# A change to a kernel

A Trainium2 kernel in raw Bass. Each change is traced through the code before it is run; then its result is given, and at the end why.

## The inputs

From the reference program:

~~~python
D_MODEL = 1024
BATCH = 1
SEQ = 256
DEPTH = 2
HEAD_DIM = 64
ROPE_DIM = HEAD_DIM // 4
ROPE_THETA = 500000.0
NORM_EPS = 1e-6
Q_BLOCK = 128
A_HEADS = D_MODEL // 128
A_WIDTH = A_HEADS * HEAD_DIM
A_PATTERNS = ((128, 1), (512, 4), (2048, 16))
B_WIDTH = D_MODEL - A_WIDTH
B_GROUP = 16
B_GROUPS = B_WIDTH // B_GROUP
B_STATE = 64
DT_MIN = 1e-3
DT_MAX = 1e-1
C_HEADS = D_MODEL // HEAD_DIM
C_NOPE = HEAD_DIM - ROPE_DIM
C_VDIM = HEAD_DIM
C_LATENT = D_MODEL // 4
IDX_HEADS = 8
IDX_DIM = 64
TOPK_MAX = 256
C_SPLITS = (C_HEADS * ROPE_DIM, C_HEADS * C_NOPE, C_LATENT, ROPE_DIM, IDX_HEADS * IDX_DIM, IDX_DIM)
C_IN = sum(C_SPLITS) + IDX_HEADS
FF_DENSE = ((8 * D_MODEL // 3 + 127) // 128) * 128
N_EXPERTS = 8
TOP_K_EXPERTS = 2
FF_EXPERT = 7 * D_MODEL // 2
kernel_name = 'hybrid_dilated_s5_dsa_moe_adaln'
~~~

The reference program's inputs, by name, type and shape:

~~~text
x: float32 [1, 256, 1024]
c: float32 [1, 1024]
w_ada: float32 [2, 1024, 6144]
b_ada: float32 [2, 6144]
g_mix: float32 [2, 1024]
g_ffn: float32 [2, 1024]
g_final: float32 [1024]
e_w_in: float32 [1, 1024, 2048]
e_w_out: float32 [1, 1024, 1024]
s5_a_re: float32 [1, 32, 64]
s5_a_im: float32 [1, 32, 64]
s5_log_dt: float32 [1, 32]
s5_b_re: float32 [1, 32, 64, 16]
s5_b_im: float32 [1, 32, 64, 16]
s5_c_re: float32 [1, 32, 16, 64]
s5_c_im: float32 [1, 32, 16, 64]
s5_d: float32 [1, 32, 16]
s5_w_glu: float32 [1, 512, 512]
s5_b_glu: float32 [1, 512]
ff_w_gate: float32 [1, 1024, 2816]
ff_w_up: float32 [1, 1024, 2816]
ff_w_down: float32 [1, 2816, 1024]
o_w_in: float32 [1, 1024, 1880]
o_w_out: float32 [1, 1024, 1024]
mla_g_kv: float32 [1, 256]
mla_w_uk: float32 [1, 256, 16, 48]
mla_w_uv: float32 [1, 256, 16, 64]
moe_w_router: float32 [1, 1024, 8]
moe_b_router: float32 [1, 8]
moe_w_gate: float32 [1, 8, 1024, 3584]
moe_w_up: float32 [1, 8, 1024, 3584]
moe_w_down: float32 [1, 8, 3584, 1024]
~~~

## The kernel

This version passes the check below. Parts that the changes do not touch are left out, as marked.

~~~python
import numpy as np
from contextlib import ExitStack
import concourse.bass as bass
from concourse import mybir
F32 = mybir.dt.float32
F32R = mybir.dt.float32r
U32 = mybir.dt.uint32
I32 = mybir.dt.int32
ALU = mybir.AluOpType
ACT = mybir.ActivationFunctionType
AX = mybir.AxisListType
P = 128
D = 1024
S = 256
NT = S // P
KD = D // P
# ... lines 17 to 34 left out
E = 8
FE = 3584
MB = FE // 512
SLOT = 4096
CHUNK, NB = 1024, 4
NCI = 4
# ... lines 41 to 54 left out
C_IOTA = 3 * P
C_CNT = C_IOTA + S
C_NEG = C_CNT + KW
# ... lines 58 to 65 left out
def constants():
# ... lines 67 to 72 left out
    for t in range(NT):
# ... lines 74 to 76 left out
        c[:, C_CNT + a:C_CNT + b] = n
# ... lines 78 to 88 left out
class Places:
    def __init__(self, nc, base, size):
        self.nc, self.base, self.size = nc, base, size
    def at(self, name, offset, shape, dt=F32):
        assert offset + int(np.prod(shape[1:])) <= self.size, name
        return self.nc.alloc_sbuf_tensor_at(name, shape, dt, offset=self.base + 4 * offset)
class Steps:
    def __init__(self, eng, sem):
        self.eng, self.sem, self.n = eng, sem, 0
        self.reg, self.per, self.at = None, 0, 0
# ... lines 99 to 107 left out
    def enter(self, reg, first, per):
        self.reg, self.per, self.at = reg, per, self.n
        self.n -= first * per
    def leave(self, first, turns):
        assert self.n + first * self.per == self.at + self.per, (self.n, self.at, self.per)
        self.n = self.at + turns * self.per
        self.reg = None
def trunk(nc, A, out):
    ctx = ExitStack()
    with ctx:
        def sb(name, shape, dt=F32):
# ... lines 119 to 126 stand in the diff
        g_col = sb("g_col", [P, 4, KD])
        bias_rows = sb("bias_rows", [P, P])
        mod_a = sb("mod_a", [P, 2, KD])
        mod_b = sb("mod_b", [P, 2, KD])
        stat = sb("stat", [P, 32])
# ... lines 132 to 138 left out
        job_tab = sb("job_tab", [P, 3 * E], I32)
        AT_UT, AT_ADA, AT_WIDE, AT_WORK = 0, KD * S, KD * S + 6 * D, KD * S + 6 * D + 2 * SLOT
        WORK = 9600
        base = (nc.sbuf_base + 31) // 32 * 32
        arena = sb("arena", [P, AT_WORK + WORK])
        at = Places(nc, base, AT_WORK + WORK).at
        uT = at("uT", AT_UT, [P, KD, S])
        ada = at("ada", AT_ADA, [P, 6 * D])
        phase_buf = at("phase_buf", AT_WIDE, [P, 2, SLOT])
        work = at("work", AT_WORK, [P, WORK])
        ring_more = at("ring_more", AT_UT, [P, NS1 - NS0, SLOT])
        w_hi = at("w_hi", AT_WIDE, [P, NB, CHUNK], F32R)
        w_lo = at("w_lo", AT_WIDE + NB * CHUNK, [P, NB, CHUNK], F32R)
        ps = [ctx.enter_context(nc.psum_tensor(f"ps{i}", [P, 512], F32)) for i in range(8)]
# ... lines 153 to 158 left out
        def cos(t, heads):
            return cst[:, C_COS + t * HALF:C_COS + (t + 1) * HALF].unsqueeze(1).broadcast_to([P, heads, HALF])
        def sin(t, heads):
            return cst[:, C_SIN + t * HALF:C_SIN + (t + 1) * HALF].unsqueeze(1).broadcast_to([P, heads, HALF])
        class Region:
            def __init__(self, buf, size, at=0):
                self.buf, self.size, self.at = buf, size, at
            def take(self, *shape):
                n = int(np.prod(shape))
                a = self.buf[:, self.at:self.at + n]
                self.at += n
                assert self.at <= self.size, self.at
                if len(shape) == 1:
                    return a
                names = "abcd"[:len(shape)]
                return a.rearrange(f"p ({' '.join(names)}) -> p {' '.join(names)}",
                                   **{x: s for x, s in zip(names, shape)})
# ... lines 176 to 178 left out
        hn = W0.take(NT, D)
        qk_tok = hn
# ... lines 181 to 190 left out
        WA = Region(ada, 6 * D)
# ... lines 192 to 231 left out
        late_in = sem("late_in")
# ... lines 233 to 236 left out
        hi_ready, lo_ready, chunk_done = sem("hi_ready"), sem("lo_ready"), sem("chunk_done")
# ... lines 238 to 242 left out
        h_ready = sem("h_ready")
        rms_ready = sem("rms_ready")
        hn_ready = sem("hn_ready")
        hnT_done = sem("hnT_done")
# ... lines 247 to 277 left out
        experts_done = sem("experts_done")
        selT_ready = sem("selT_ready")
        y_sb_ready = sem("y_sb_ready")
        scatter_done = sem("scatter_done")
        scatter_added = sem("scatter_added")
# ... lines 283 to 288 stand in the diff
        AT_X = AT_WORK + W1.at
        kcat = W1.take(NT, C_HEADS, HD)
        ckvT = W1.take(2, S)
        qiT = W1.take(4, S)
        kiT = W1.take(S)
        score = W1.take(KW)
        assert W1.at >= NT * D + 2 * KD * S
        x_hi = at("x_hi", AT_X, [P, KD, S], F32R)
        x_lo = at("x_lo", AT_X + KD * S, [P, KD, S], F32R)
# ... lines 298 to 305 left out
        WA1 = Region(ada, 6 * D)
        qT1 = WA1.take(8, S)
        kT1 = WA1.take(8, S)
        v1 = WA1.take(NT, D)
        W2 = Region(work, WORK, NT * D + 2 * KD * S)
        mid = W2.take(NT, FW)
        AT_M = AT_WORK + W2.at
        mT_hi = at("mT_hi", AT_M, [P, NT, 3, P], F32R)
        mT_lo = at("mT_lo", AT_M + NT * 3 * P, [P, NT, 3, P], F32R)
        W2.take(2 * NT * 3 * P)
        W3 = Region(work, WORK, NT * D)
        e_hi = at("e_hi", AT_WORK + W3.at, [P, KD, P], F32R)
        e_lo = at("e_lo", AT_WORK + W3.at + KD * P, [P, KD, P], F32R)
        W3.take(2 * KD * P)
        eT_hi = at("eT_hi", AT_WORK + W3.at, [P, 2, 4, P], F32R)
        eT_lo = at("eT_lo", AT_WORK + W3.at + 2 * 4 * P, [P, 2, 4, P], F32R)
        W3.take(2 * 2 * 4 * P)
# ... lines 323 to 329 stand in the diff
        cur = W3.take(NT, 2)
        lg = W3.take(NT, E)
        top = W3.take(NT, E)
        rt = W3.take(NT, 48)
        possel = W3.take(NT, E + 1)
# ... lines 335 to 340 stand in the diff
        fills = [0] * NS1
        users = {"weights": 0, "ada": 0, "split": 0}
        last = [None] * NS1
        def slot_ap(s):
            return ring[:, s, :] if s < NS0 else ring_more[:, s - NS0, :]
# ... lines 346 to 362 left out
        def ada_item(layer, sec, half):
            a = sec * D + half * 512
            got = item(w_ada[layer, :, a:a + 512], KD, 512, "ada")
            ada_items.append((got, (layer * 6 + sec) * KD + half * 4))
        def e_in_item(i):
            return item(A["e_w_in"][0, :, i * 512:(i + 1) * 512], KD, 512, "weights")
# ... lines 369 to 374 left out
        glu_w = item(A["s5_w_glu"][0], 4, 512, "weights")
        e_out = [item(A["e_w_out"][0, :, i * 512:(i + 1) * 512], KD, 512, "weights") for i in range(2)]
        def ff_pieces(kind, b, slot):
            if kind in ("gate", "up"):
                return [(block_ap(slot, KD, FW), kp(A["ff_w_" + kind][0])[:, :, bass.ds(b * FW, FW)])]
            dst = block_ap(slot, 3, D)
            rows = A["ff_w_down"][0, bass.ds(b * FW, FW), :]
# ... lines 382 to 384 left out
        ff_slot = {k: (n_item[0] + j) % NS0 for j, k in enumerate(("gate", "up", "down"))}
# ... lines 386 to 396 left out
        ff_chunk = {k: NCI * j for j, k in enumerate(FFK)}
# ... lines 398 to 421 left out
        moe_c0 = users["split"]
# ... lines 423 to 427 left out
        NI = len(moe_items)
        assert NI % NS1 == 0
        PER = NI // NS1
        CE = NCI * NI
# ... lines 432 to 488 left out
        def _(sp):
            def load(entry):
                slot, pieces, before = entry
                if before is not None:
                    sp.wait_ge(used[before[0]], before[1])
                for dst, src in pieces:
                    sp.dma_start(dst, src).then_inc(fill[slot], 16)
            def small(name, src):
                at_, n = rows_at[name]
                sp.dma_start(vec_rows[at_:at_ + n, :], src.rearrange("o (k p) -> (o k) p", p=P)).then_inc(rows_in, 16)
            flat = lambda ap: ap.rearrange("o a b -> o (a b)")
            small("c", A["c"])
            small("a_re", flat(A["s5_a_re"]))
            small("a_im", flat(A["s5_a_im"]))
            sp.dma_start(bias_rows[0:BROWS, :], A["b_ada"].rearrange("l (k p) -> (l k) p", p=P)).then_inc(bias_in, 16)
            for e in static_before:
                load(e)
            def ff_load(k, b):
                for dst, src in ff_pieces(k, b - 1 if k == "down" else b, ff_slot[k]):
                    sp.dma_start(dst, src).then_inc(fill[ff_slot[k]], 16)
            for k in FFK:
                sp.wait_ge(used[ff_last1[k][0]], ff_last1[k][1])
                ff_load(k, 1)
            with sp.Fori(0, FB - 2) as i:
                for k in FFK:
                    sp.wait_ge(lo_ready, i * CB + (ff_chunks1 + ff_chunk[k] + NCI))
# ... lines 515 to 517 left out
            def moe_load(m, e):
                kind, b = moe_items[m]
                s = m % NS1
                if kind == "down":
                    src = A["moe_w_down"][0, bass.ds(e, 1), b * 512:(b + 1) * 512, :]
                    sp.dma_start(block_ap(s, 4, D), src.rearrange("e (k p) n -> p (e k) n", p=P)).then_inc(fill[s], 16)
                else:
                    src = A["moe_w_" + kind][0, bass.ds(e, 1), :, b * 512:(b + 1) * 512]
                    sp.dma_start(block_ap(s, KD, 512), src.rearrange("e (k p) n -> p (e k) n", p=P)).then_inc(fill[s], 16)
            for m in moe_order:
                sp.wait_ge(used[moe_last0[m][0]], moe_last0[m][1])
                moe_load(m, 0)
            sp.wait_ge(router_done, 1)
            for m in range(NS0, NS1):
                moe_load(m, 0)
            def moe_wait(m, e):
                sp.wait_ge(lo_ready, e * CE + (moe_c0 + NCI * (m - NS1 + 1)))
            with sp.Fori(0, E - 1) as e:
                for m in range(NS1, NI):
                    moe_wait(m, e)
                    moe_load(m, e)
                for m in range(NS1):
                    moe_wait(NI + m, e)
                    moe_load(m, e + 1)
            for m in range(NS1, NI):
# ... lines 543 to 549 stand in the diff
                        job = sp.value_load(job_tab[0:1, bass.ds(e + E, 1)], min_val=E, max_val=2 * E)
# ... lines 551 to 556 stand in the diff
        @block.gpsimd
        def _(pool):
            step = Steps(pool, pool_steps)
            par = lambda i: s5_p[:, i, :]
            def mul(o, a, b):
# ... lines 562 to 566 left out
            def sub(o, a, b):
                step.wait()
                return step(nc.gpsimd.tensor_tensor(o, a, b, ALU.subtract))
# ... lines 570 to 572 left out
            with nc.allow_non_contiguous_dma(reason="small parameters"):
                pool.dma_start(w_r[:, :, :], A["moe_w_router"][0].rearrange("(k p) e -> p k e", p=P)).then_inc(late_in, 16)
                pool.dma_start(b_r[:, :], A["moe_b_router"].broadcast_to([P, E])).then_inc(late_in, 16)
            with nc.allow_non_contiguous_dma(reason="small parameters"):
                for i, n in enumerate(("re", "im")):
                    pool.dma_start(c_in[:, i, :, :], A["s5_c_" + n].rearrange("o (t g) c p -> (g c) (o t) p", t=4)).then_inc(s5_in, 16)
                for i, n in enumerate(("re", "im")):
                    pool.dma_start(b_in[:, i, :, :], A["s5_b_" + n].rearrange("o (j g) p c -> (g p) (o j) c", g=2)).then_inc(s5_in, 16)
# ... lines 581 to 618 left out
            for n in range(NSMALL):
                m = 1 << n
                er = powers[:, n, 0, :].unsqueeze(2).broadcast_to([P, NCH, m])
                ei = powers[:, n, 1, :].unsqueeze(2).broadcast_to([P, NCH, m])
# ... lines 623 to 644 left out
            f = lambda i: par(i).unsqueeze(2).broadcast_to([P, NCH, C_S5])
            for i, (x, y, op) in enumerate(((0, 1, ALU.subtract), (1, 0, ALU.add))):
# ... lines 647 to 651 left out
            for j in range(NCH):
# ... lines 653 to 655 left out
                z = zbuf[:, j % 2]
                o = post[:, j % 2]
                if j == 0:
                    pool.wait_ge(phase_ready, 1)
                    pool.wait_ge(qkT_done, 4)
# ... lines 661 to 668 stand in the diff
            pending = [False]
            def release(w):
                if pending[0]:
                    w.then_inc(weights_used, 1)
                    pending[0] = False
            def mm3(o, xh, xl, wh, wl, start, stop):
                mm(o, xh, wh, start=start, stop=False)
                mm(o, xh, wl, start=False, stop=False)
                return mm(o, xl, wh, start=False, stop=stop)
# ... lines 678 to 680 left out
            def s5_transposes():
                pe.wait_ge(s5_pads, 8)
                pe.wait_ge(mod_ready, 1)
                for i, bank in enumerate((5, 6, 7, 4)):
                    pad = (b_pad, c_pad)[i // 2]
                    for t in range(4):
                        w = tr(ps[bank][:, t * P:(t + 1) * P], pad[:, i % 2, t, :])
                    w.then_inc(s5_padT, 1)
            def matvec(i, bank):
                (ap, got), row = ada_items[i]
                arrived(got)
                for k in range(KD):
                    j = 32 * (k % 4)
                    w = mm(ps[bank][j:j + 32, :], c_col[:, k:k + 1].broadcast_to([P, 32]), ap[:, k, :],
# ... lines 695 to 697 left out
                for q in range(4):
                    w = mm(ps[bank][0:32, q * P:(q + 1) * P], ident[0:BROWS, row + q:row + q + 1].broadcast_to([BROWS, 32]),
                           bias_rows[0:BROWS, :], start=False, stop=q == 3, tile_position=(0, 0))
                w.then_inc(ada_done, 1)
            def columns_of(i, part, bank, c):
                pe.wait_ge(part_ready, i + 1)
                for q in range(4):
                    w = mm(ps[bank][:, c + q:c + q + 1], part[:, q * P:(q + 1) * P], sel_col, start=True, stop=True)
                return w
            def gate_of(i, part, bank):
                pe.wait_ge(part_ready, i + 1)
                mm(ps[bank][:, :], sel_col.broadcast_to([P, P]), part, start=True, stop=True).then_inc(mod_summed, 1)
            def norm(n):
                for t in range(NT):
                    pe.wait_ge(hn_ready, NT * n + t + 1)
                    for k in range(KD):
                        c = (k % 2) * S + t * P
                        w = tr(ps[k // 2][:, c:c + P], hn[:, t, k * P:(k + 1) * P])
                        if t == 0 and k == 0:
                            release(w)
                        if t == NT - 1 and k % 2:
                            w.then_inc(hnT_done, 1)
            def arrived(got):
                pe.wait_ge(fill[got[0]], got[1])
            def project(w_item, n, banks, xT, waits=(), last_sem=None):
                ap, got = w_item
                arrived(got)
                for t in range(NT):
                    if waits:
                        pe.wait_ge(*waits[t])
                    for k in range(KD):
                        w = mm(ps[banks[t]][:, 0:n], xT[:, k, t * P:(t + 1) * P], ap[:, k, 0:n],
# ... lines 730 to 752 left out
            def weigh(n, v, hh, cat0):
# ... lines 754 to 763 left out
                mm(o[r, P:2 * P], v[:, 1, hc], p_[:, 2 * P:3 * P], start=False, stop=True).then_inc(o_done, 1)
# ... lines 765 to 869 left out
            def chunk_mm(q, c, outs, xh, xl, ks, rhs, n, first, final, signal=True):
                pe.wait_ge(lo_ready, q + 1)
# ... lines 872 to 892 left out
            def ff_down(q, u0, first, final):
                pe.wait_ge(midT_ready, u0 + 2)
                for c in range(NCI):
                    i = min(c, 2)
                    n = FT[i][1]
                    pe.wait_ge(lo_ready, q + c + 1)
# ... lines 899 to 926 left out
            pe.wait_ge(h_ready, 8)
# ... lines 928 to 976 left out
            for i in range(IH):
# ... lines 978 to 980 left out
                for t in range(NT):
                    w = mm(ps[i % 2][:, KOFF[t]:KOFF[t] + KEYS[t]], qiT[r, i // 2, t * P:(t + 1) * P], kiT[r, 0:KEYS[t]],
# ... lines 983 to 985 left out
            for i, src in enumerate((q_tok, kcat)):
# ... lines 987 to 1031 left out
            pe.wait_ge(late_in, 16 * 2)
            for t in range(NT):
                for k in range(KD):
                    w = mm(ps[4][:, t * E:(t + 1) * E], uT[:, k, t * P:(t + 1) * P], w_r[:, k, :],
# ... lines 1036 to 1040 left out
            mm(ps[5][:, 0:E], tri, member(0), start=True, stop=True)
            mm(ps[5][:, E:2 * E], tri, member(1), start=True, stop=False)
            mm(ps[5][:, E:2 * E], ones, member(0), start=False, stop=True)
            mm(ps[5][:, 2 * E:3 * E], ones, member(0), start=True, stop=False)
            mm(ps[5][:, 2 * E:3 * E], ones, member(1), start=False, stop=True).then_inc(pos_done, 1)
            def gather(g):
# ... lines 1047 to 1059 stand in the diff
            UF = FB * NT
            def expert(job, g, gather_next):
                def unit(b):
                    return job * MB + (UF + b)
                def chunks(kind, b):
                    return job * CE + (moe_c0 + NCI * moe_at[kind, b])
                def project(kind, b, bank):
                    for c in range(NCI):
                        chunk_mm(chunks(kind, b) + c, c, [ps[bank][:, :]], eh, el, (2 * c, 2 * c + 1), halves(512), 512,
# ... lines 1069 to 1074 left out
                def down(b, cs=range(NCI)):
                    pe.wait_ge(midT_ready, unit(b) + 1)
                    for c in cs:
                        pe.wait_ge(lo_ready, chunks("down", b) + (c + 1))
                        for half in range(2):
                            n = slice(half * 512, (half + 1) * 512)
# ... lines 1081 to 1104 left out
                down(MB - 2, (0, 1))
                transposes(MB - 1)
                down(MB - 2, (2, 3))
                down(MB - 1)
            def scatter(t, banks):
# ... lines 1110 to 1115 stand in the diff
            pe.wait_ge(tables_ready, 1)
            n_over = pe.value_load(job_tab[0:1, 2 * E:2 * E + 1], min_val=0, max_val=E)
            with pe.If(n_over > 0):
                with pe.Fori(0, E) as e:
                    n_e = pe.value_load(job_tab[0:1, bass.ds(e, 1)], min_val=0, max_val=S)
                    with pe.If(n_e > OVER):
                        job = pe.value_load(job_tab[0:1, bass.ds(e + E, 1)], min_val=E, max_val=2 * E)
# ... lines 1123 to 1125 left out
            pe.wait_ge(selT_ready, n_over + (E + 1))
            pe.wait_ge(y_sb_ready, n_over * 2 + (E * 2 + 2))
# ... lines 1128 to 1130 left out
        def _(act):
# ... lines 1132 to 1137 left out
            act.dma_start(ident, A["consts"][:, C_ID:C_ID + P]).then_inc(ident_in, 16)
            small("g_mix", A["g_mix"].rearrange("l (o d) -> o (l d)", o=1))
            small("g_ffn", A["g_ffn"].rearrange("l (o d) -> o (l d)", o=1))
            small("g_kv", A["mla_g_kv"])
            small("d", A["s5_d"].rearrange("o g c -> o (g c)"))
            small("b_glu", A["s5_b_glu"])
            act.dma_start(log_dt, A["s5_log_dt"].broadcast_to([P, G_S5])).then_inc(dt_in, 16)
            act.dma_start(h[:, :, :], x_tok).then_inc(x_in, 16)
            act.dma_start(cst[:, P:], A["consts"][:, P:]).then_inc(consts_in, 16)
# ... lines 1147 to 1149 left out
            fn(s5_p[:, LR:LI + 1, :], turned("a_re", 2 * NCH).rearrange("p (a j) -> p a j", a=2), ACT.Copy)
            fn(g_col[:, :, :], turned("g_mix", 4 * KD).rearrange("p (a k) -> p a k", a=4), ACT.Copy)
            fn(g_kv[:, :], turned("g_kv"), ACT.Copy)
            fn(s5_d[:, :], turned("d"), ACT.Copy)
            fn(s5_bg[:, :], turned("b_glu"), ACT.Copy, scale=0.5).then_inc(cols_ready, 1)
            act.wait_ge(dt_in, 16)
            for g in range(2):
                rows_g = slice(g * P_S5, (g + 1) * P_S5)
# ... lines 1158 to 1164 left out
            def pads():
                act.wait_ge(s5_in, 16 * 4)
                act.wait_ge(consts_in, 16)
                for i in range(2):
                    for g in range(2):
                        fn(c_pad[:, i, :, g * P_S5:(g + 1) * P_S5], c_in[:, i, :, :], ACT.Copy,
                           scale=cst[:, C_HM + g:C_HM + g + 1]).then_inc(s5_pads, 1)
                for i in range(2):
                    act.wait_ge(bbar_ready, i + 1)
                    for g in range(2):
                        rows_g = slice(g * P_S5, (g + 1) * P_S5)
                        fn(b_pad[rows_g, i, :, :].rearrange("p t (j x) -> p (t j) x", x=2 * C_S5)[:, :, g * C_S5:(g + 1) * C_S5],
                           b_bar[rows_g, i, :, :], ACT.Copy).then_inc(s5_pads, 1)
            def s5_weights():
                for i, (dst, scale) in enumerate(((s5_bT[:, 0], 1.0), (s5_bT[:, 1], 1.0), (s5_cT[:, 0], 1.0),
                                                  (s5_cT[:, 1], -1.0), (s5_cT[:, 2], -1.0))):
                    bank = ps[(5, 6, 7, 7, 4)[i]]
                    act.wait_ge(s5_padT, (1, 2, 3, 3, 4)[i])
                    fn(dst, bank[:, :].rearrange("p (t q) -> p t q", t=4), ACT.Copy, scale=scale).then_inc(s5_wT_ready, 1)
            def part_out(i, part, bank, summed=0):
# ... lines 1185 to 1187 left out
                fn(part, ps[bank][:, :], ACT.Copy).then_inc(part_ready, 1)
            def gate_out(row, half, bank, summed):
                act.wait_ge(mod_summed, summed)
                fn(gate_row[:, row, half * 512:(half + 1) * 512], ps[bank][:, :], ACT.Copy).then_inc(gate_ready, 1)
            def rms(src, junk, width, n):
# ... lines 1193 to 1196 left out
                fn(stat[:, 2:4], stat[:, 0:2], ACT.Sqrt, bias=eps[:, 0:1], scale=1.0 / width).then_inc(rms_ready, 1)
            def norm_stats(n):
                if n == 0:
                    act.wait_ge(x_in, 16)
                elif n < 4:
                    act.wait_ge(h_ready, 4 * n)
# ... lines 1203 to 1206 left out
            def norm_out(n):
                m = n % 2
                act.wait_ge(mod_ready, n + 1)
                for k in (0, 1, 4, 5):
                    act.wait_ge(hnT_done, 4 * n + k // 2 + 1)
                    fn(uT[:, k, :], ps[k // 2][:, (k % 2) * S:(k % 2 + 1) * S], ACT.Identity, scale=mod_a[:, m, k:k + 1],
                       bias=mod_b[:, m, k:k + 1]).then_inc(uT_ready, 1)
            def norm_hi(n):
                for k in range(KD):
                    act.wait_ge(uT_ready, KD * n + k + 1)
                    fn(x_hi[:, k, :], uT[:, k, :], ACT.Copy).then_inc(x_hi_ready, 1)
            def high(q, c, src, n=P):
# ... lines 1219 to 1221 left out
                fn(w, src, ACT.Copy).then_inc(hi_ready, 1)
# ... lines 1223 to 1241 left out
            def head_out(n, dst, pair):
                act.wait_ge(o_done, n + 1)
                fn(dst[:, pair, :], ps[4 + pair % 2][:, 0:S], ACT.Copy).then_inc(cat_ready, 1)
            def probsT_out(n):
# ... lines 1246 to 1248 left out
                fn(pT[:, n % 2, :], ps[2 + n % 2][:, 0:KW], ACT.Copy).then_inc(pT_ready, 1)
# ... lines 1250 to 1254 left out
            for i in range(4):
                act.wait_ge(proj_done, i + 1)
                t, a = i % 2, (i // 2) * 512
                fn(heads(qk_tok[:, t, a:a + 512], 8)[:, :, ROPE:], heads(ps[i][:, :], 8)[:, :, ROPE:],
                   ACT.Copy).then_inc(nope_done, 1)
            s5_weights()
            for t in range(NT):
                act.wait_ge(proj_done, 5 + t)
                fn(v_tok[:, t, :], ps[4 + t][:, :], ACT.Copy).then_inc(vs_ready, 1)
            for i in range(2):
                act.wait_ge(proj_done, 7 + i)
                fn(s_inT[:, 2 * i:2 * i + 2, :], ps[6 + i][:, :].rearrange("p (c s) -> p c s", c=2), ACT.Copy).then_inc(vs_ready, 1)
            for i, dst in ((1, qT), (3, kT)):
                act.wait_ge(qkT_done, i + 1)
                fn(dst[:, 2:4, :], ps[i][:, :].rearrange("p (c s) -> p c s", c=2), ACT.Copy).then_inc(qkT_ready, 1)
# ... lines 1270 to 1300 left out
            def midT_high(u0):
                for t in range(NT):
# ... lines 1303 to 1305 left out
                    fn(mT_hi[0:n, t, 2, :], ps[2 + t][0:n, 2 * P:3 * P], ACT.Copy).then_inc(midT_hi_ready, 1)
            norm_stats(1)
            act.wait_ge(h_ready, 4)
# ... lines 1309 to 1330 left out
            def evac(j):
                if j in (1, 2):
                    act.wait_ge(chunk_done, proj_end(j))
                    for t in range(NT):
                        fn(q_tok[:, t, 8 * j - 8:8 * j, ROPE:], heads(ps[2 * j + t][:, 0:384], 8), ACT.Copy).then_inc(nope_done, 1)
                if j == 3:
                    act.wait_ge(chunk_done, proj_end(j))
                    for t in range(NT):
                        fn(ckr[:, t, :], ps[6 + t][:, 0:LAT + ROPE], ACT.Copy).then_inc(nope_done, 1)
                if j == 4:
                    act.wait_ge(chunk_done, proj_end(j))
                    for t in range(NT):
                        fn(q_i[:, t, :, ROPE:], heads(ps[t][:, :], 8)[:, :, ROPE:], ACT.Copy).then_inc(nope_done, 1)
# ... lines 1344 to 1358 left out
            for i in range(4):
                t, half = i // 2, i % 2
                act.wait_ge(kv_done, i + 1)
                fn(kcat[:, t, 8 * half:8 * half + 8, ROPE:], heads(ps[4 + i][:, 0:384], 8), ACT.Copy).then_inc(kn_ready, 1)
            for i in range(2):
                act.wait_ge(idxT_done, i + 1)
                fn(qiT[:, 2 * i:2 * i + 2, :], ps[4 + i][:, :].rearrange("p (c s) -> p c s", c=2), ACT.Copy).then_inc(idxT_ready, 1)
# ... lines 1366 to 1370 left out
            for i in range(8):
                act.wait_ge(qkT_done, 5 + i)
                dst = (qT1, kT1)[i // 4]
                fn(dst[:, 2 * (i % 4):2 * (i % 4) + 2, :], ps[4 + i % 4][:, :].rearrange("p (c s) -> p c s", c=2),
                   ACT.Copy).then_inc(qkT_ready, 1)
# ... lines 1376 to 1384 left out
                if hh % 2 == 0:
                    part_out(16 + i, parts2[:, i % 2, :], 6, (0, 0, 8, 9, 10, 11, 12, 13)[i])
                probsT_out(n)
                if hh % 2 and i in (0, 1, 6, 7):
                    gate_out(i // 4, i % 2, 7, (8, 9, 0, 0, 0, 0, 14, 15)[i])
# ... lines 1390 to 1395 stand in the diff
            def slots_in(g):
                for i in range(2):
                    act.wait_ge(gather_done, g * 2 + (i + 1))
                    for k in range(4 * i, 4 * i + 4):
                        w = fn(x_e[:, k, :], ps[6 + i][:, (k % 4) * P:(k % 4 + 1) * P], ACT.Identity, scale=mod_a[:, 1, k:k + 1],
                               bias=mod_b[:, 1, k:k + 1])
                    w.then_inc(x_e_ready, 1)
            def slots_high(g):
                for i in range(2):
                    act.wait_ge(x_e_ready, g * 2 + (i + 1))
                    fn(e_hi[:, 4 * i:4 * i + 4, :], x_e[:, 4 * i:4 * i + 4, :], ACT.Copy).then_inc(e_hi_ready, 1)
            def expert(job, g, gather_next):
                def convert(kind, b, cs=range(NCI)):
                    m = moe_at[kind, b]
                    item_high(job * CE + (moe_c0 + NCI * m), m % NS1,
                              job * (16 * PER) + (moe_fill0[m % NS1] + 16 * (m // NS1 + 1)), moe_chunk, cs)
                def silu_of(b):
                    act.wait_ge(chunk_done, job * CE + (moe_c0 + NCI * (moe_at["gate", b] + 1)))
                    act.wait_ge(midT_done, job * MB + (UF + b))
                    fn(mid_e[:, :], ps[0][:, :], ACT.Silu).then_inc(silu_done, 1)
                def midT_high_of(b):
                    act.wait_ge(midT_done, job * MB + (UF + b + 1))
                    fn(eT_hi[:, b % 2, :, :], ps[2][:, :].rearrange("p (i t) -> p i t", i=4), ACT.Copy).then_inc(midT_hi_ready, 1)
# ... lines 1419 to 1434 left out
                if gather_next:
                    act.wait_ge(chunk_done, job * CE + (moe_c0 + NCI * (moe_at["up", MB - 1] + 1)))
# ... lines 1437 to 1443 left out
            with act.If(act.value_load(job_tab[0:1, 2 * E:2 * E + 1], min_val=0, max_val=E) > 0):
                with act.Fori(0, E) as e:
                    n_e = act.value_load(job_tab[0:1, bass.ds(e, 1)], min_val=0, max_val=S)
                    with act.If(n_e > OVER):
                        job = act.value_load(job_tab[0:1, bass.ds(e + E, 1)], min_val=E, max_val=2 * E)
# ... lines 1449 to 1453 left out
        def _(dve):
# ... lines 1455 to 1461 left out
            def columns(i, layer, summed, bank):
# ... lines 1463 to 1467 left out
            def low(q, c, src, n=P):
                dve.wait_ge(hi_ready, q + 1)
                f = src.free_size()
                V.tensor_tensor(w_lo[0:n, c, 0:f], src, w_hi[0:n, c, 0:f].bitcast(F32), ALU.subtract).then_inc(lo_ready, 1)
# ... lines 1472 to 1474 left out
            def norm_scale(n, count):
                dve.wait_ge(rms_ready, count)
                chained(V.reciprocal(stat[:, 4:6], stat[:, 2:4]))
                for t in range(NT):
                    V.tensor_scalar(hn[:, t, :], h[:, t, :], stat[:, 4 + t:5 + t], None, ALU.mult).then_inc(hn_ready, 1)
            def norm_out(n):
                m = n % 2
                for k in (2, 3, 6, 7):
                    dve.wait_ge(hnT_done, 4 * n + k // 2 + 1)
                    V.tensor_scalar(uT[:, k, :], ps[k // 2][:, (k % 2) * S:(k % 2 + 1) * S], mod_a[:, m, k:k + 1], mod_b[:, m, k:k + 1],
                                    ALU.mult, ALU.add).then_inc(uT_ready, 1)
            def norm_split(n):
                m = n % 2
                for k in range(KD):
                    dve.wait_ge(hnT_done, 4 * n + k // 2 + 1)
                    V.tensor_scalar(uT[:, k, :], ps[k // 2][:, (k % 2) * S:(k % 2 + 1) * S], mod_a[:, m, k:k + 1],
                                    mod_b[:, m, k:k + 1], ALU.mult, ALU.add).then_inc(uT_ready, 1)
                for k in range(KD):
                    dve.wait_ge(x_hi_ready, KD * (n - 1) + k + 1)
                    V.tensor_tensor(x_lo[:, k, :], uT[:, k, :], x_hi[:, k, :].bitcast(F32), ALU.subtract).then_inc(x_ready, 1)
# ... lines 1495 to 1529 left out
            def residual(gates, m, base, in0=None):
                dve.wait_ge(gate_ready, gates)
                for i in range(4):
# ... lines 1533 to 1541 left out
                    V.tensor_tensor(x, x, tmp, ALU.add).then_inc(h_ready, 1)
# ... lines 1543 to 1632 left out
            def midT_low(u0):
                for t in range(NT):
# ... lines 1635 to 1638 left out
                    V.tensor_tensor(mT_lo[0:n, t, 2, :], ps[2 + t][0:n, 2 * P:3 * P], mT_hi[0:n, t, 2, :].bitcast(F32),
                                    ALU.subtract).then_inc(midT_ready, 1)
# ... lines 1641 to 1682 left out
            chained(V.reciprocal(stat[:, 4:6], stat[:, 2:4]))
            for t in range(NT):
                V.tensor_scalar(ckr[:, t, 0:LAT], ckr[:, t, 0:LAT], stat[:, 4 + t:5 + t], None, ALU.mult).then_inc(ckv_ready, 1)
            for t in range(NT):
                dve.wait_ge(chunk_done, proj_end(5))
                kk = k_iw[:, t, :]
                step(V.tensor_copy(kk[:, ROPE:HD], ps[2 + t][:, ROPE:HD]))
                step(V.tensor_scalar(kk[:, 2 * HD:], ps[2 + t][:, HD:HD + IH], IH ** -0.5, None, ALU.mult))
                rope(kk[:, 0:HD].unsqueeze(1), ps[2 + t][:, 0:HD].unsqueeze(1), t, 1, rope_done)
                dve.wait_ge(rope_done, 9 + t)
                step.wait()
                step(V.tensor_copy(kk[:, HD:2 * HD], kk[:, 0:HD]))
# ... lines 1695 to 1697 left out
            for t in range(NT):
                kr = kr_t[:, :].unsqueeze(1)
                rope(kr, ckr[:, t, LAT:].unsqueeze(1), t, 1, dve_steps)
                step.n += 1
                step.wait()
                V.tensor_copy(kcat[:, t, :, 0:ROPE], kr.broadcast_to([P, C_HEADS, ROPE])).then_inc(rope_done, 1)
# ... lines 1704 to 1710 left out
            for i in range(IH):
                dve.wait_ge(relu_ready, i + 1)
                for t in range(NT):
                    c = slice(KOFF[t], KOFF[t] + KEYS[t])
# ... lines 1715 to 1732 left out
            chained(V.tensor_scalar(selneg, selneg, BIG, None, ALU.subtract))
# ... lines 1734 to 1740 left out
                if hh == 12:
                    columns(1, 1, 13, 7)
            residual(6, 0, 4)
            norm_scale(3, 5)
# ... lines 1745 to 1750 stand in the diff
            step(V.memset(possel[:, :, E:E + 1], -1.0))
            step(V.memset(comb[:, :, E:E + 1], 0.0))
            step.wait()
            for t in range(NT):
# ... lines 1755 to 1760 left out
            V.tensor_tensor(rt[:, :, 41:42], top[:, :, 1:2], top[:, :, 0:1], ALU.subtract).then_inc(gap_ready, 1)
# ... lines 1762 to 1783 left out
            step(V.tensor_copy(job_tab[:, 0:E], cnt))
            step(V.tensor_copy(job_tab[:, 2 * E:2 * E + 1], rnd[:, E - 1:E]))
            step.wait()
            chained(V.tensor_tensor(rnd, rnd, over, ALU.subtract))
            chained(V.tensor_scalar(rnd, rnd, float(E), None, ALU.add))
            V.tensor_copy(job_tab[:, E:2 * E], rnd).then_inc(tables_ready, 1)
            for t in range(NT):
                step(V.tensor_copy(info[:, t, 0:1], cst[:, C_TOK + t:C_TOK + t + 1]))
            UF = FB * NT
            def select(e, g, rnd_):
                step.wait()
                for t in range(NT):
                    step(V.tensor_scalar(cur[:, t, 0:1], possel[:, t, bass.ds(e, 1)], float(-P * rnd_), None, ALU.add))
                    step(V.tensor_copy(info[:, t, 1:2], comb[:, t, bass.ds(e, 1)]))
                step.wait()
                for t in range(NT):
                    w = V.tensor_scalar(sel[:, t, :], iota(P), cur[:, t, 0:1], None, ALU.is_equal)
# ... lines 1801 to 1803 left out
            def slots_low(g):
                for i in range(2):
                    dve.wait_ge(e_hi_ready, g * 2 + (i + 1))
                    k = slice(4 * i, 4 * i + 4)
                    V.tensor_tensor(e_lo[:, k, :], x_e[:, k, :], e_hi[:, k, :].bitcast(F32), ALU.subtract).then_inc(e_ready, 1)
# ... lines 1809 to 1813 left out
            def expert(job, e_next, g, gather_next):
                def convert(kind, b, cs=range(NCI)):
                    m = moe_at[kind, b]
                    item_low(job * CE + (moe_c0 + NCI * m), m % NS1, moe_chunk, cs)
                def mids_of(b):
                    dve.wait_ge(chunk_done, job * CE + (moe_c0 + NCI * (moe_at["up", b] + 1)))
                    dve.wait_ge(silu_done, job * MB + (UF + b + 1))
                    V.tensor_tensor(mid_e[:, :], mid_e[:, :], ps[1][:, :], ALU.mult).then_inc(mid_ready, 1)
                def midT_low_of(b):
                    dve.wait_ge(midT_hi_ready, job * MB + (UF + b + 1))
                    V.tensor_tensor(eT_lo[:, b % 2, :, :], ps[2][:, :].rearrange("p (i t) -> p i t", i=4),
                                    eT_hi[:, b % 2, :, :].bitcast(F32), ALU.subtract).then_inc(midT_ready, 1)
# ... lines 1826 to 1864 left out
            def y_out(job, half):
                dve.wait_ge(chunk_done, job * CE + moe_c0)
                dve.wait_ge(scatter_done, job * 4)
                n = slice(half * 512, (half + 1) * 512)
                V.tensor_tensor(y_sb[:, n], ps[4 + half][:, :], gate_row[:, 1, n], ALU.mult).then_inc(y_sb_ready, 1)
            def scattered(job, t, half, bank):
                dve.wait_ge(scatter_done, job * 4 + (2 * t + half + 1))
                y = h[:, t, half * 512:(half + 1) * 512]
                V.tensor_tensor(y, y, ps[bank][:, :], ALU.add).then_inc(scatter_added, 1)
# ... lines 1874 to 1882 left out
            n_over = dve.value_load(job_tab[0:1, 2 * E:2 * E + 1], min_val=0, max_val=E)
            with dve.If(n_over > 0):
                with dve.Fori(0, E) as e:
                    n_e = dve.value_load(job_tab[0:1, bass.ds(e, 1)], min_val=0, max_val=S)
                    with dve.If(n_e > OVER):
                        job = dve.value_load(job_tab[0:1, bass.ds(e + E, 1)], min_val=E, max_val=2 * E)
# ... lines 1889 to 1893 left out
            n_jobs = n_over + E
# ... lines 1895 to 1897 left out
                scattered(n_jobs, 0, half, 6 + half)
            for half in range(2):
                scattered(n_jobs, 1, half, 4 + half)
            dve.wait_ge(scatter_added, n_jobs * 4 + 4)
            V.memset(eps[:, :], EPS).then_inc(experts_done, 1)
# ... lines 1903 to 1911 stand in the diff
        "ff_w_gate", "ff_w_up", "ff_w_down", "o_w_in", "o_w_out", "mla_g_kv", "mla_w_uk", "mla_w_uv",
        "moe_w_router", "moe_b_router", "moe_w_gate", "moe_w_up", "moe_w_down"]
def kernel(**inputs):
    import concourse.bacc as bacc
    from concourse.bass_utils import run_bass_kernel_spmd as run
# ... lines 1917 to 1925 left out
    out = nc.dram_tensor("out_0", (1, S, D), F32, kind="ExternalOutput").ap()
# ... lines 1927 to 1929 left out
~~~

## The check

Each version is built for the chip and then run in the instruction-level simulator with its race detector on. The run must end, and the outputs must be finite and agree with the reference within bounds. A version can fail by a data race, a semaphore race, a deadlock, NaN or inf, wrong values, a read of memory that it has not written, or a refusal by the build. The simulator fills memory that was never written with NaN and refuses most reads of bytes that still belong to an earlier tile.

## Change 1, to the kernel above

~~~diff
--- before.py
+++ after.py
@@ -119,8 +119,11 @@
             return ctx.enter_context(nc.sbuf_tensor(name, shape, dt))
         def sem(name):
             return ctx.enter_context(nc.semaphore(name))
+        place = lambda: (nc.sbuf_base + 31) // 32 * 32
+        cst_base = place()
         cst = sb("cst", [P, NC])
         h = sb("h", [P, NT, D])
+        gate_base = place()
         gate_row = sb("gate_row", [P, 2, D])
         ring = sb("ring", [P, NS0, SLOT])
         c_col = sb("c_col", [P, KD])
@@ -283,6 +286,9 @@
         eps_ready = sem("eps_ready")
         final_steps = sem("final_steps")
         stat_ready = sem("stat_ready")
+        hn_hi_ready = sem("hn_hi_ready")
+        hn_split = sem("hn_split")
+        g_last_in = sem("g_last_in")
         W1 = Region(work, WORK - 256)
         q_tok = W1.take(NT, C_HEADS, HD)
         ctxT = q_tok.rearrange("p t h d -> p (t h d)").rearrange("p (k s) -> p k s", k=KD)
@@ -323,7 +329,8 @@
         x_e = W3.take(KD, P)
         y_sb = W3.take(D)
         mid_e = W3.take(512)
-        sel = W3.take(NT, P)
+        sel = at("sel", AT_WORK + W3.at, [P, NT, P], F32R)
+        W3.take(NT * P)
         selT = W3.take(S)
         info = W3.take(NT, 2)
         slot_info = W3.take(2)
@@ -335,6 +342,10 @@
         comb = W3.take(NT, E + 1)
         jobs = W3.take(3 * E)
         final_y = hn
+        hn_hi = [nc.alloc_sbuf_tensor_at(f"hn_hi{t}", [P, D], F32R, offset=a)[:, :]
+                 for t, a in enumerate((gate_base, cst_base + 4 * C_CNT))]
+        hn_lo = at("hn_lo", AT_WORK, [P, NT, D], F32R)
+        g_last = ring[:, 0, 0:D]
         w_ada = A["w_ada"]
         kp = lambda ap: ap.rearrange("(k p) n -> p k n", p=P)
         stream = []
@@ -543,7 +554,8 @@
                 moe_wait(m, E - 1)
                 moe_load(m, E - 1)
             sp.wait_ge(tables_ready, 1)
-            with sp.If(sp.value_load(job_tab[0:1, 2 * E:2 * E + 1], min_val=0, max_val=E) > 0):
+            n_over = sp.value_load(job_tab[0:1, 2 * E:2 * E + 1], min_val=0, max_val=E)
+            with sp.If(n_over > 0):
                 with sp.Fori(0, E) as e:
                     n_e = sp.value_load(job_tab[0:1, bass.ds(e, 1)], min_val=0, max_val=S)
                     with sp.If(n_e > OVER):
@@ -551,6 +563,8 @@
                         for m in range(NI):
                             moe_wait(m, job)
                             moe_load(m, e)
+            sp.wait_ge(lo_ready, n_over * CE + (moe_c0 + CE * E))
+            sp.dma_start(g_last, A["g_final"].unsqueeze(0).broadcast_to([P, D])).then_inc(g_last_in, 16)
             sp.wait_ge(y_final, 2)
             sp.dma_start(out_tok, final_y).then_inc(out_stored, 16)
             sp.wait_ge(out_stored, 16)
@@ -661,8 +675,6 @@
                 for i in range(2):
                     w = nc.gpsimd.tensor_tensor(o[:, i], z, phase[:, i, j, :].unsqueeze(1).broadcast_to([P, 2, S]), ALU.mult)
                 w.then_inc(post_ready, 1)
-            pool.wait_ge(h_ready, 12)
-            pool.dma_start(gate_row[:, 0, :], A["g_final"].unsqueeze(0).broadcast_to([P, D])).then_inc(late_in, 16)
         @block.tensor
         def _(pe):
             mm = nc.tensor.matmul
@@ -1047,13 +1059,14 @@
                 pe.wait_ge(sel_ready, g + 1)
                 for bank in range(2):
                     for k in range(4):
-                        kk = 4 * bank + k
+                        o = ps[6 + bank][:, k * P:(k + 1) * P]
+                        d = slice((4 * bank + k) * P, (4 * bank + k + 1) * P)
                         for t in range(NT):
-                            w = mm(ps[6 + bank][:, k * P:(k + 1) * P], hn[:, t, kk * P:(kk + 1) * P], sel[:, t, :],
-                                   start=t == 0, stop=t == NT - 1)
+                            mm(o, hn_hi[t][:, d], sel[:, t, :], start=t == 0, stop=False)
+                            w = mm(o, hn_lo[:, t, d], sel[:, t, :], start=False, stop=t == NT - 1)
                     w.then_inc(gather_done, 1)
                 for t in range(NT):
-                    w = mm(ps[3][:, 0:2], sel[:, t, :], info[:, t, :], start=t == 0, stop=t == NT - 1)
+                    w = mm(ps[3][:, 0:2], sel[:, t, :].bitcast(F32), info[:, t, :], start=t == 0, stop=t == NT - 1)
                 w.then_inc(info_done, 1)
             eh = lambda k, t: e_hi[:, k, :]
             el = lambda k, t: e_lo[:, k, :]
@@ -1110,6 +1123,7 @@
                 for half in range(2):
                     mm(ps[banks[half]][:, :], selT[:, t * P:(t + 1) * P], y_sb[:, half * 512:(half + 1) * 512],
                        start=True, stop=True).then_inc(scatter_done, 1)
+            pe.wait_ge(hn_split, NT)
             gather(0)
             with pe.Fori(0, E) as e:
                 expert(e, e, True)
@@ -1390,6 +1404,10 @@
             head_out(A_HEADS + C_HEADS - 1, ctxT, C_HEADS // 2 - 1)
             norm_stats(3)
             norm_out(3)
+            act.wait_ge(h_ready, 16)
+            for t in range(NT):
+                act.wait_ge(hn_ready, 3 * NT + t + 1)
+                fn(hn_hi[t], hn[:, t, :], ACT.Copy).then_inc(hn_hi_ready, 1)
             act.wait_ge(gap_ready, 1)
             fn(rt[:, :, 40:41], rt[:, :, 41:42], ACT.Exp).then_inc(gap_exp, 1)
             UF = FB * NT
@@ -1745,6 +1763,10 @@
             dve.wait_ge(late_in, 16 * 2)
             dve.wait_ge(mod_ready, 4)
             norm_out(3)
+            dve.wait_ge(hnT_done, 16)
+            for t in range(NT):
+                dve.wait_ge(hn_hi_ready, t + 1)
+                V.tensor_tensor(hn_lo[:, t, :], hn[:, t, :], hn_hi[t].bitcast(F32), ALU.subtract).then_inc(hn_split, 1)
             dve.wait_ge(router_done, 1)
             for t in range(NT):
                 step(V.tensor_tensor(lg[:, t, :], ps[4][:, t * E:(t + 1) * E], b_r[:, :], ALU.add))
@@ -1903,9 +1925,9 @@
             dve.wait_ge(rms_ready, 6)
             V.reciprocal(stat[:, 4:6], stat[:, 2:4]).then_inc(stat_ready, 1)
             dve.wait_ge(stat_ready, 1)
-            dve.wait_ge(late_in, 16 * 3)
+            dve.wait_ge(g_last_in, 16)
             for t in range(NT):
-                V.scalar_tensor_tensor(final_y[:, t, :], h[:, t, :], stat[:, 4 + t:5 + t], gate_row[:, 0, :],
+                V.scalar_tensor_tensor(final_y[:, t, :], h[:, t, :], stat[:, 4 + t:5 + t], g_last,
                                        ALU.mult, ALU.mult).then_inc(y_final, 1)
 _INS = ["x", "c", "w_ada", "b_ada", "g_mix", "g_ffn", "g_final", "e_w_in", "e_w_out", "s5_a_re", "s5_a_im",
         "s5_log_dt", "s5_b_re", "s5_b_im", "s5_c_re", "s5_c_im", "s5_d", "s5_w_glu", "s5_b_glu",
~~~

### Trace

**Step 1. The hunks in order.**
- Setup: `place()` takes the rounded `nc.sbuf_base` before `cst` and before `gate_row`, giving `cst_base` and `gate_base`.
- New semaphores: `hn_hi_ready`, `hn_split`, `g_last_in`.
- `sel` becomes an F32R tensor [P, 2, 128] at `AT_WORK + W3.at`, and `W3.take(NT * P)` reserves its 256 words.
- `hn_hi[0]` is 1024 words at `gate_base`; `hn_hi[1]` is 1024 words at `cst_base + 4 * C_CNT`; `hn_lo` is an F32R view at `AT_WORK`; `g_last` is the first 1024 words of ring slot 0.
- SP: `n_over` is named, then a `lo_ready` wait and the `g_final` load follow the overflow loop.
- Pool: the `h_ready` 12 wait and the `g_final` load into `gate_row[:, 0]` are removed.
- PE: `gather` uses hi and lo halves into banks 6 and 7, `info` uses a bitcast `sel` in bank 3, and `pe.wait_ge(hn_split, NT)` precedes `gather(0)`.
- ACT: after `norm_out(3)`, it waits `h_ready` 16, then `hn_ready` 7 and 8, and copies `hn` to `hn_hi`.
- DVE: after `norm_out(3)`, it waits `hnT_done` 16, then subtracts in place into `hn_lo`, incrementing `hn_split`.
- DVE tail: waits `g_last_in` 16 and multiplies by `g_last`.

**Step 2. Bytes of the aliases.** `hn = W0.take(NT, D)` appears to be the start of `work`, and `hn_lo` at `AT_WORK` spans 2048 words, so the split is meant to be in place. `W3` starts at `NT * D` = 2048, so `e_hi` and `sel` lie past it. `gate_row` row 0 is 1024 words, exactly `hn_hi[0]`; row 1, read by `y_out`, stays intact.

`hn_hi[1]` covers `cst` columns 640 to 1663, since `C_CNT` = 384 + 256 = 640. The `iota` columns, 384 to 639, lie below 640, and so do the identity and `tri` columns, if the left-out lines place them in the first 384. `C_TOK` is read later by `step(V.tensor_copy(info[:, t, 0:1], cst[:, C_TOK + t:...]))`. The lines that define `C_TOK` and `NC` are left out, so whether it or the start of `h` is covered stays undecided.

**Step 3. Operand types.** `gather` multiplies F32R `hn_hi` and `hn_lo` by F32R `sel`. The ACT copy writes `hn_hi`, the DVE subtraction writes `hn_lo`, and `V.tensor_scalar(sel[:, t, :], iota(P), ...)` writes `sel` under its F32R name. The info matmul bitcasts `sel` to F32 beside F32 `info`, so both sides match. The lines that build `selT` are left out.

The group in `gather`: for k = 0, t = 0, hi has `start=True`, lo `start=False`; for t = 1, hi and lo accumulate and the last has `stop=True`. The next k starts at column 128 of the same bank and clears the bank's bits, but the earlier group is complete. As the Trainium skill's PSUM page says, such a start clears bits and leaves data alone. Columns 0 to 127 keep their sum.

**Step 4. Does removing the Pool load starve a `late_in` wait?** The increments left are `w_r` and `b_r`, 32 in all. PE and DVE both wait for `16 * 2`. The only printed wait for 48 was in the DVE tail and is replaced by `g_last_in`, which one DMA raises by 16. The counts agree.

**Step 5. Is ring slot 0 free for `g_last`?** Jobs number E + `n_over`, each with `CE` chunks. After the last, `lo_ready` is `moe_c0 + CE * E + n_over * CE`, the added wait. `low` follows `hi_ready` for each chunk, so both readers of the slot have finished the last chunk. All fills precede this wait by their `fill` waits. The load is ordered and closes.

**Step 6. Does DVE overwrite `hn` too early?** The transposes of norm 3 read `hn`. `norm` increments `hnT_done` for odd k at t = 1, that is 4 per norm, so norm 3 ends at 16. The DVE wait for 16 covers PE, and `hn_hi_ready` t + 1 covers ACT's reads. The `hn_ready` values are 2 per norm; norm 3 gives 7 and 8, which `3 * NT + t + 1` names. This place holds, provided ACT reaches its copies.

**Step 7. Does ACT reach them?** Its new first line is `act.wait_ge(h_ready, 16)`. Who raises `h_ready`? The only printed increment is in `residual`: `V.tensor_tensor(x, x, tmp, ALU.add).then_inc(h_ready, 1)` inside `for i in range(4)`, 4 per call. The counts used elsewhere fit one call per finished sublayer: `norm_stats(n)` waits `4 * n` for n = 1, 2, 3, so 4, 8 and 12; PE waits for 8 before layer 1.

The printed call `residual(6, 0, 4)` comes just before `norm_scale(3, 5)`. Its gate count is 6, at 2 halves per gate, which makes it the third residual. After it `h_ready` = 12. That agrees with the removed Pool line, which waited for 12 before overwriting `gate_row[:, 0]`, the row that this residual reads last.

**Step 8. Can a fourth group of increments come?** The last sublayer is the MoE. Its additions into `h` are in `scattered`, which increments `scatter_added`, not `h_ready`. The final norm rests on `experts_done`. So no printed path carries 12 to 16. Some body lines of `residual` and of DVE are left out, but the three consumer counts all point to 4 per residual.

Could a later unseen increment rescue the wait? DVE passes `norm_out(3)` and `hnT_done` 16, then stops at `dve.wait_ge(hn_hi_ready, 1)`, which only ACT raises after its `h_ready` wait. Anything DVE does after that point, `scattered` included, lies behind the block. Only an increment before it could help.

**Step 9. The other queues.** PE finishes the router matmuls, then waits on DVE for the later tables, and `pe.wait_ge(hn_split, NT)` needs DVE's split. SP waits for `tables_ready` or for `lo_ready` of expert chunks, which ACT and DVE never make. ACT waits for an `h_ready` count that no printed path reaches, and DVE waits behind it on ACT for `hn_hi_ready`: a hang with no data dependence on the inputs.

**Step 10. Weighing.** The count 16 against a reachable 12 stops every schedule, before any `hn_hi` byte is written. The possible cover of `C_TOK` or of `h` by `hn_hi[1]` would be met only afterwards and rests on unseen constants. The forecast is a hang at `act.wait_ge(h_ready, 16)`, with DVE held at `hn_hi_ready`. The remaining doubt is an increment of `h_ready` in a left-out line.

Verdict before the run: it deadlocks (chance of passing: 8 in 100).

### Result

The version deadlocked.

~~~text
DeadlockException: Deadlock detected!
simulate(): machine quiescent with 37 timeline(s) still parked — deadlock:
  core 0 I-2960: parked on SemWait { wait: SyncWait { sync_type: semaphore, id: 156, ant_name: Some("member_ready"), wait_mode: sem_ge_imm, wait_value: Some(1), wait_reg: None }, receive_overhead_ns: 29 }
  core 0 I-5566: parked on SemWait { wait: SyncWait { sync_type: semaphore, id: 132, ant_name: Some("h_ready"), wait_mode: sem_ge_imm, wait_value: Some(16), wait_reg: None }, receive_overhead_ns: 4 }
  core 0 I-7704: parked on SemWait { wait: SyncWait { sync_type: semaphore, id: 175, ant_name: Some("hn_hi_ready"), wait_mode: sem_ge_imm, wait_value: Some(1), wait_reg: None }, receive_overhead_ns: 7 }
[cut]
~~~

## Trying a fix

Steps 7 to 9 found this fault. The message shows `h_ready` parked at 16 and `hn_hi_ready` parked at 1, held behind it; `member_ready` at 1 waits downstream. The repair must name 12, the third residual's last count, which protects `gate_row[:, 0]`.

~~~diff
--- before.py
+++ after.py
@@ -1405,5 +1405,5 @@
             norm_stats(3)
             norm_out(3)
-            act.wait_ge(h_ready, 16)
+            act.wait_ge(h_ready, 12)
             for t in range(NT):
                 act.wait_ge(hn_ready, 3 * NT + t + 1)
~~~

Three residuals of four increments reach 12, so ACT makes both copies, DVE splits `hn` and PE can gather. The last reads of `gate_row[:, 0]` precede that count, so the overwrite stays ordered. The remaining risk is what the hang hid: `hn_hi[1]` spans 1024 words from `C_CNT`, and the printed lines show neither `C_TOK` nor `NC`. Wrong values or a race there would be a second fault, but the placement looks deliberate. Chance of passing: 77 in 100.

The patched version passed the check.

The pass confirms that 12 is reachable and that no second fault showed in the simulator; the patched version was not run on a chip. The patch cures the fault and gives up nothing: `norm_stats(3)` already makes ACT wait for 12, so the line adds no order. The try's claim that the repair must name 12 was therefore too strict: deleting the line would leave the same order. That `gate_row[:, 0]` is last read before 12 rests on left-out lines of `residual`, and the forecast's "looks deliberate" was a guess.

## Why change 1 failed

A wait for at least a count passes only if increments that do not depend on that wait can reach the count; the code's own series of 4, 8 and 12 decides it here. Before the change, ACT asked for no more than 12 in `norm_stats(3)`, and Pool waited for the same 12 before it refilled `gate_row[:, 0]`. A chip would hang too (not run): the Trainium skill's page on debugging hangs names unsatisfiable semaphore waits as a cause.

The trace in hindsight. Steps 7 to 9 decided it, and the run bears them out. Step 8 rested partly on left-out lines of `residual` and of DVE; the deadlock settles that no unseen increment brings the count to 16. Step 2 left open whether `hn_hi[1]`, at `cst` columns 640 to 1663, covers `C_TOK` or the start of `h`. The patched version keeps that placement and passed, so the check found no harm in it.

To carry over. When a change adds a wait on an existing semaphore, count the increments that all queues can make without that wait having passed, and compare with the counts other waits use at the same stage. Here the fourth sublayer signals another semaphore, so extending the series 4, 8, 12 to 16 hangs.
